# A change to a kernel

A Trainium2 kernel in raw Bass. Each change is traced through the code before it is run; then its result is given, and at the end why.

## The inputs

From the reference program:

~~~python
D_MODEL = 2048
BATCH = 1
SEQ = 512
DEPTH = 1
DEC_BATCH = 8
DEC_SEQ = 4
PAST_LEN = 4096
PAGE_SIZE = 128
D_RNN = D_MODEL // 2
RNN_HEADS = 8
RNN_HEAD_DIM = D_RNN // RNN_HEADS
RNN_CONV_W = 4
LRU_C = 8.0
D_CONV = D_MODEL // 2
CONV_W = 31
N_KEYS = 128
N_EXPERTS = N_KEYS * N_KEYS
PEER_HEADS = 8
PEER_TOPK = 16
D_KEY = 256
D_HALF = D_KEY // 2
PEER_BLOCK = 128
EPS = 1e-6
IN_COLS = 2 * D_RNN + 2 * D_CONV + 2 * D_MODEL
kernel_name = 'hawk_conformer_peer_hybrid_step'
_drawn_inputs = setup_inputs
def setup_inputs(seed: int = 0) -> dict:
    key = jax.random.key(seed)
    ks = jax.random.split(key, 32)
    nrm = jax.random.normal
    f32 = jnp.float32
    u_lam = jax.random.uniform(ks[10], (DEPTH, D_RNN), f32, 0.9, 0.999)
    sig_lam = u_lam ** (1.0 / LRU_C)
    lam = jnp.log(sig_lam) - jnp.log1p(-sig_lam)
    return {
        'x_prompt': nrm(ks[0], (BATCH, SEQ, D_MODEL), f32),
        'x_sample': nrm(ks[1], (DEC_BATCH, DEC_SEQ, D_MODEL), f32),
        'state_rnn_conv': nrm(ks[2], (DEPTH, DEC_BATCH, RNN_CONV_W - 1, D_RNN), f32),
        'state_rnn_h': 0.5 * nrm(ks[3], (DEPTH, DEC_BATCH, D_RNN), f32),
        'state_cm_conv': 0.5 * nrm(ks[4], (DEPTH, DEC_BATCH, CONV_W - 1, D_CONV), f32),
        'g_mix': 1.0 + 0.02 * nrm(ks[5], (DEPTH, D_MODEL), f32),
        'w_in': nrm(ks[6], (DEPTH, D_MODEL, IN_COLS), f32) * D_MODEL ** -0.5,
        'w_rconv': nrm(ks[7], (DEPTH, RNN_CONV_W, D_RNN), f32) * RNN_CONV_W ** -0.5,
        'b_rconv': 0.01 * nrm(ks[8], (DEPTH, D_RNN), f32),
        'w_r': nrm(ks[9], (DEPTH, RNN_HEADS, RNN_HEAD_DIM, RNN_HEAD_DIM), f32) * RNN_HEAD_DIM ** -0.5,
        'b_r': 0.01 * nrm(ks[11], (DEPTH, D_RNN), f32),
        'w_i': nrm(ks[12], (DEPTH, RNN_HEADS, RNN_HEAD_DIM, RNN_HEAD_DIM), f32) * RNN_HEAD_DIM ** -0.5,
        'b_i': 0.01 * nrm(ks[13], (DEPTH, D_RNN), f32),
        'lam': lam,
        'w_a': nrm(ks[14], (DEPTH, D_RNN, D_MODEL), f32) * D_RNN ** -0.5,
        'w_cconv': nrm(ks[15], (DEPTH, CONV_W, D_CONV), f32) * CONV_W ** -0.5,
        'b_cconv': 0.01 * nrm(ks[16], (DEPTH, D_CONV), f32),
        'ln_g': 1.0 + 0.02 * nrm(ks[17], (DEPTH, D_CONV), f32),
        'ln_b': 0.01 * nrm(ks[18], (DEPTH, D_CONV), f32),
        'w_b': nrm(ks[19], (DEPTH, D_CONV, D_MODEL), f32) * D_CONV ** -0.5,
        'w_out': nrm(ks[20], (DEPTH, D_MODEL, D_MODEL), f32) * D_MODEL ** -0.5,
        'g_ffn': 1.0 + 0.02 * nrm(ks[21], (DEPTH, D_MODEL), f32),
        'w_q': nrm(ks[22], (DEPTH, D_MODEL, PEER_HEADS * D_KEY), f32) * D_MODEL ** -0.5,
        'keys1': nrm(ks[23], (DEPTH, PEER_HEADS, N_KEYS, D_HALF), f32) * D_HALF ** -0.5,
        'keys2': nrm(ks[24], (DEPTH, PEER_HEADS, N_KEYS, D_HALF), f32) * D_HALF ** -0.5,
        'u_tab': nrm(ks[25], (DEPTH, N_EXPERTS, D_MODEL), f32) * D_MODEL ** -0.5,
        'v_tab': 0.25 * nrm(ks[26], (DEPTH, N_EXPERTS, D_MODEL), f32),
        'g_final': 1.0 + 0.02 * nrm(ks[27], (D_MODEL,), f32),
    }
def setup_inputs(seed=0):
    import zlib
    import numpy as np
    out = dict(_drawn_inputs(seed))
    spreads = {}
    factors = {'b_r': 21.518,
     'b_i': 8.0,
     'b_cconv': 4.781,
     'ln_g': 4.267,
     'ln_b': 7.125,
     'g_ffn': 3.164,
     'g_final': 7.938}
    for name, (base, spread) in spreads.items():
        noise = np.random.default_rng([zlib.crc32(name.encode()), seed]).standard_normal(out[name].shape)
        drawn = base * np.exp(spread * noise) if base else spread * noise
        out[name] = __import__('jax').numpy.asarray(drawn.astype(out[name].dtype))
    for name, factor in factors.items():
        out[name] = (out[name] * factor).astype(out[name].dtype)
    return out
~~~

## The kernel

This version passes the check below. Parts that the changes do not touch are left out, as marked.

~~~python
import concourse.bass as bass
from concourse import mybir
from contextlib import ExitStack
F32 = mybir.dt.float32
F32R = mybir.dt.float32r
I32 = mybir.dt.int32
U32 = mybir.dt.uint32
ALU = mybir.AluOpType
ACT = mybir.ActivationFunctionType
AX = mybir.AxisListType
P = 128
D = 2048
DC = D // P
CH = 1024
CC = CH // P
TP = 512
NB, NS = 8, 4
TS = NB * NS
T = TP + TS
TH = T // 2
TX = TP + P
NT = TX // P
RW, CW = 4, 31
RPAD = RW - 1 + NS
CPAD = CW - 1 + NS
RFLAT = RW - 1 + TP + NB * RPAD
CFLAT = CW - 1 + TP + NB * CPAD
SCAN = TP + NB * (NS + 1)
NK = 128
HEADS = 8
TOPK = 16
UNITS = 4 * HEADS + 2
SLOTS = 4
EPS = 1e-6
LRU_C = 8.0
LOW = -3.0e38
PAIR = ((0, 1), (2, 3))
NA, NBT = P + TS, 3 * P
COLS = (slice(NBT, T), slice(0, NBT))
WIDTH = (NA, NBT)
TILES = (slice(0, 2), slice(2, 5))
UNITS_A = HEADS + 2
UNITS_B = 3 * HEADS
ROWS_A = UNITS_A * TOPK
SLOTS_U, SLOTS_V = 3, 2
V_LAG = TOPK + 2
V_AHEAD = V_LAG + 1
TIDY = 19
STEPS_Q = {2: (0, 0), 3: (0, 4), 4: (4, 8), 5: (8, 10), 6: (10, 12), 7: (12, 14)}
LEAD = 2
USES_CC = 2 * CC
USES_G = 3 * DC // 2 + DC // 2 + HEADS
PER_CHUNK = 20 + CW + 4
ARENA_AT = 16512
ARENA = 53072
KP = 8
PIECE = KP * P
R_WR, R_BR, R_BRG, R_BIG, R_LAM = 0, 4, 5, 6, 7
R_WC, R_BC, R_LNG, R_LNB, R_GM = 8, 39, 40, 41, 42
R_SRC, R_SH, R_N = 44, 68, 76
E_RCP, E_CCP, E_HP, E_RCS, E_CCS, E_HS, E_N = 0, 3, 33, 34, 58, 90, 98
def steps_branch(m):
    return 14 + 6 * m, 20 + 6 * m
def steps_out(j):
    return 110 + 2 * j, 112 + 2 * j
def steps_query(h):
    return 144 + 4 * h, 148 + 4 * h
class Steps:
    def __init__(self, eng, sem):
        self.eng, self.sem, self.base, self.n = eng, sem, 0, 0
    def mark(self, ins):
        ins.then_inc(self.sem, 1)
        self.n += 1
    def link(self, ins, alone=False):
        self.mark(ins)
        self.eng.wait_ge(self.sem, self.base + self.n)
        if alone:
            part(self.eng)
    def before(self, back):
        self.eng.wait_ge(self.sem, self.base + self.n + 1 - back)
    def enter(self, i, per):
        self.start, self.per = self.base + self.n, per
        self.base, self.n = i * per + self.start, 0
    def leave(self, trips):
        assert self.n == self.per, (self.n, self.per)
        self.base, self.n = self.start + trips * self.per, 0
def part(eng):
    eng.nop(nofuse=True)
def hybrid_step(nc, x_prompt, x_sample, state_rnn_conv, state_rnn_h, state_cm_conv, g_mix, w_in,
                w_rconv, b_rconv, w_r, b_r, w_i, b_i, lam, w_a, w_cconv, b_cconv, ln_g, ln_b, w_b,
                w_out, g_ffn, w_q, keys1, keys2, u_tab, v_tab, g_final,
                y_prompt, y_sample, rc_p, h_p, cc_p, rc_s, h_s, cc_s):
    w_in_v = w_in.rearrange("l (k p) n -> p (l k) n", p=P)
    w_a_v = w_a.rearrange("l (k p) n -> p (l k) n", p=P)
    w_b_v = w_b.rearrange("l (k p) n -> p (l k) n", p=P)
    w_out_v = w_out.rearrange("l (k p) n -> p (l k) n", p=P)
    w_q_v = w_q.rearrange("l (k p) n -> p (l k) n", p=P)
    w_r_v = w_r.rearrange("l h i j -> i (l h) j")
    w_i_v = w_i.rearrange("l h i j -> i (l h) j")
    u_rows = u_tab.rearrange("l e d -> (l e) d")
    v_rows = v_tab.rearrange("l e d -> (l e) d")
    xs_rows = x_sample.rearrange("b s d -> (b s) d")
    xs_out = y_sample.rearrange("b s d -> (b s) d")
    with ExitStack() as ctx:
        def sb(name, n, dt=F32):
            return ctx.enter_context(nc.sbuf_tensor(name, [P, n], dt))
        def sem(name):
            return ctx.enter_context(nc.semaphore(name))
        sb("arena", ARENA)
        regions = []
        def region(at, n, dt=F32):
            regions.append(nc.alloc_sbuf_tensor_at(f"region{len(regions)}", [P, n], dt, offset=ARENA_AT + 4 * at))
            return regions[-1][:, :]
        o_w = 2 * DC * T
        o_2 = o_w + 8 * PIECE
        o_3 = o_2 + NT * D
        o_k = o_3 + NT * D
        o_f = o_k + 2048
        o_g = o_f + 2 * TX
        o_m = o_g + 1216
        xh = region(0, DC * T, F32R).rearrange("p (k t) -> p k t", t=T)
        xl = region(DC * T, DC * T, F32R).rearrange("p (k t) -> p k t", t=T)
        xh_f, xl_f = xh.bitcast(F32), xl.bitcast(F32)
        wlo_t = region(o_w, 4 * PIECE, F32R)
        whi_t = region(o_w + 4 * PIECE, 4 * PIECE, F32R)
        wlo = [wlo_t[:, s * PIECE:(s + 1) * PIECE] for s in range(4)]
        whi = [whi_t[:, s * PIECE:(s + 1) * PIECE] for s in range(4)]
        wraw = [region(o_w + s * PIECE, PIECE) for s in range(4)]
        whi_f = [whi[s].bitcast(F32) for s in range(4)]
        junk = region(0, D)
        xp = region(DC * T, DC * T).rearrange("p (k t) -> p k t", t=T)
        reg_d = region(o_2, NT * D)
        reg_c = region(o_3, NT * D)
        xt = reg_c.rearrange("p (t d) -> p t d", d=D)
        o_h = o_2 + 9896
        reg_h = region(o_h, 2 * CC * T + CC * E_N)
        ha = reg_h[:, 0:CC * T].rearrange("p (c t) -> p c t", t=T)
        dc = reg_h[:, CC * T:2 * CC * T].rearrange("p (c t) -> p c t", t=T)
        ex = reg_h[:, 2 * CC * T:2 * CC * T + CC * E_N].rearrange("p (c e) -> p c e", e=E_N)
        o_u = o_h + CC * T
        o_b = o_2 + 3072
        xa = region(0, 2 * D).rearrange("p (t d) -> p t d", d=D)
        xna = region(2 * D, 2 * D).rearrange("p (t d) -> p t d", d=D)
        sc_s = region(4 * D, 2 * 2 * NK).rearrange("p (n s k) -> p n s k", s=2, k=NK)
        merged = [region(2 * D, DC * NA).rearrange("p (m t) -> p m t", t=NA),
                  region(o_b, DC * NBT).rearrange("p (m t) -> p m t", t=NBT)]
        silu = [region(o_2 + 6032, CC * NA).rearrange("p (c t) -> p c t", t=NA),
                region(o_2, CC * NBT).rearrange("p (c t) -> p c t", t=NBT)]
        xnta = region(o_b, DC * NA).rearrange("p (k t) -> p k t", t=NA)
        xntb = [region(at, CC * NBT).rearrange("p (k t) -> p k t", t=NBT) for at in (o_2, o_h)]
        xnb = region(o_b, 3 * D).rearrange("p (t d) -> p t d", d=D)
        junk_n = [region(3 * D, D), region(o_h, D)]
        u_a = [region(at, D) for at in (o_w + 4 * PIECE, o_w + 6 * PIECE, o_u)]
        v_a = [region(at, D) for at in (o_u + D, o_u + 2 * D)]
        u_b = [region(at, D) for at in (o_w + 4 * PIECE, o_w + 6 * PIECE, o_u, 2 * D)]
        v_b = [region(at, D) for at in (o_u + D, o_u + 2 * D, 3 * D, o_2)]
        xfb = [region(at, D) for at in (o_w, o_w + 2 * PIECE, o_h)]
        xf = [xa[:, 0, :], xa[:, 1, :], xfb[0], xfb[1], xfb[2]]
        gffn = [region(o_u + 2 * D, D), region(o_2, D)]
        gfin = region(o_h + D, D)
        assert o_h + 2 * D <= o_u and o_u + 3 * D <= o_k and o_b + 3 * D <= o_h
        def xn_tile(u):
            return xna[:, u >> 3, :] if u < UNITS_A else xnb[:, (u - UNITS_A) >> 3, :]
        def xnt(g, k):
            return xnta[:, k, :] if g == 0 else xntb[k // CC][:, k % CC, :]
        def scores(u):
            if HEADS <= u < UNITS_A:
                return sc_s[:, u - HEADS]
            t, h = (3, u) if u < HEADS else divmod(u - UNITS_A, HEADS)
            return xp[:, 2 * h:2 * h + 2, t * P:(t + 1) * P]
        reg_k = region(o_k, 2048)
        reg_f = region(o_f, 2 * TX)
        reg_g = region(o_g, 1216)
        keysT = reg_k.rearrange("p (s h k) -> p s h k", s=2, h=HEADS)
        diag = reg_k.rearrange("p (k m) -> p k m", m=P)
        rows = reg_d[:, 0:CH]
        cmrows = reg_d[:, CH:3 * CH].rearrange("p (a n) -> p a n", a=2)
        krows = reg_d[:, 3 * CH:5 * CH].rearrange("p (s h d) -> p s h d", s=2, h=HEADS)
        at = [0]
        def cut(n):
            at[0] += n
            return reg_d[:, at[0] - n:at[0]]
        yg, ig = cut(T), cut(T)
        xcv, bb, hh, acc31, sums = cut(576), cut(SCAN), cut(SCAN), cut(TP), cut(TS)
        rg, th, t1, t2, cg = (cut(T) for _ in range(5))
        assert 3072 <= at[0] - 5 * T and at[0] == 6032
        xrpad, glupad, aa = cut(576), cut(816), cut(SCAN)
        cmT = cut(CC * NB * (CW - 1)).rearrange("p (c e) -> p c e", c=CC)
        assert at[0] <= o_h - o_2
        spare_gate = region(o_b + 3 * D, NBT)
        assert o_b + 3 * D + NBT <= o_h
        sg = [(reg_f[:, 0:NBT], reg_f[:, NBT:2 * NBT]), (reg_f[:, 2 * NBT:3 * NBT], spare_gate)]
        blockT = [reg_f[:, j * NBT:(j + 1) * NBT] for j in range(2)]
        atm = [0]
        reg_m = region(o_m, ARENA - o_m)
        def cutm(n):
            atm[0] += n
            return reg_m[:, atm[0] - n:atm[0]]
        w_all = cutm(UNITS * TOPK)
        idx_all = cutm(UNITS * TOPK).bitcast(I32)
        sel_t, ones, par_t, gw_t, small, iota_s = cutm(2 * P), cutm(P), cutm(CC * R_N), cutm(2 * P), cutm(96), cutm(16)
        assert atm[0] <= ARENA - o_m
        rows_out = reg_g[:, 0:CH]
        sel = sel_t.rearrange("p (s m) -> p s m", s=2)
        ident = sel[:, 0, :]
        par = par_t.rearrange("p (c r) -> p c r", r=R_N)
        gw = gw_t.rearrange("p (s j) -> p s j", s=2)
        cneg, cpos = small[:, 0:8], small[:, 8:16]
        sp_a, sp_b, sp_c, sp_d = (small[:, 16 + 8 * j:24 + 8 * j] for j in range(4))
        ssq, rstd, eps = small[:, 48:53], small[:, 56:61], small[:, 64:65]
        mask = small[:, 68:72]
        at2 = [0]
        def cutf(n, dt=None):
            at2[0] += n
            v = reg_g[:, at2[0] - n:at2[0]]
            return v if dt is None else v.bitcast(dt)
        eq = cutf(512)
        scur = eq[:, 0:256].rearrange("p (s k) -> p s k", s=2)
        swork, cwork = eq[:, 256:512].rearrange("p (s k) -> p s k", s=2), eq[:, 256:512]
        cand = cutf(256)
        top = cutf(32).rearrange("p (s k) -> p s k", s=2)
        topi = cutf(32, U32).rearrange("p (s k) -> p s k", s=2)
        topf = cutf(32).rearrange("p (s k) -> p s k", s=2)
        sv, si = cutf(16), cutf(16, U32)
        ab = cutf(32, U32).rearrange("p (s k) -> p s k", s=2)
        abf, ei = cutf(32), cutf(32).rearrange("p (s k) -> p s k", s=2)
        idx_u = [cutf(16, I32) for _ in range(2)]
        idx_v = [cutf(16, I32) for _ in range(2)]
        dots = [cutf(16) for _ in range(2)]
        gate = [cutf(16) for _ in range(2)]
        gel, ex16, nmax, esum, ersum = cutf(16), cutf(16), cutf(1), cutf(1), cutf(1)
        assert at2[0] <= 1216
        ps = ctx.enter_context(nc.psum_tensor("ps", [P, 4, 1024], F32))
        halves = [ps[:, j, :].rearrange("p (a n) -> p a n", a=2)[:, :, 0:TH] for j in range(4)]
        def bank(b):
            return ps[:, b // 2, 512 * (b % 2):512 * (b % 2) + 512]
        acc = [ps[:, 2 * j:2 * j + 2, :].rearrange("p a n -> p (a n)") for j in range(2)]
        const_ready = sem("const_ready")
        rows_in, cm_in, keys_in = sem("rows_in"), sem("cm_in"), sem("keys_in")
        x_in = [sem(f"x_in{t}") for t in range(NT)]
        ssq_ready, rms_sqrt, xn_ready = sem("ssq_ready"), sem("rms_sqrt"), sem("xn_ready")
        stagedT, staged_read = sem("stagedT"), sem("staged_read")
        xT_done, xT_act, xT_dve = sem("xT_done"), sem("xT_act"), sem("xT_dve")
        exp_lam, lam_abs, lru_ready = sem("exp_lam"), sem("lam_abs"), sem("lru_ready")
        w_landed = [sem(f"w_landed{s}") for s in range(4)]
        hi_ready = [sem(f"hi_ready{s}") for s in range(4)]
        lo_ready = [sem(f"lo_ready{s}") for s in range(4)]
        half_used = [sem(f"half_used{p}") for p in range(2)]
        x_again, x1_out, x1_back = sem("x_again"), sem("x1_out"), sem("x1_back")
        xp_ready, xb_again = sem("xp_ready"), sem("xb_again")
        gate_half, out_half, q_half = sem("gate_half"), sem("out_half"), sem("q_half")
        gw_landed = sem("gw_landed")
        xr_done, yr_done, ca_done, cb_done = sem("xr_done"), sem("yr_done"), sem("ca_done"), sem("cb_done")
        rgate_done, igate_done = sem("rgate_done"), sem("igate_done")
        xr_padded, yg_ready, xcv_ready = sem("xr_padded"), sem("yg_ready"), sem("xcv_ready")
        rg_ready, ig_ready, decay_ready = sem("rg_ready"), sem("ig_ready"), sem("decay_ready")
        beta2_ready, beta_ready, ha_ready = sem("beta2_ready"), sem("beta_ready"), sem("ha_ready")
        cg_ready, glu_ready, dc_ready = sem("cg_ready"), sem("glu_ready"), sem("dc_ready")
        mean_done, mean_read, centered = sem("mean_done"), sem("mean_read"), sem("centered")
        sq_ready, sq_used, sd_ready = sem("sq_ready"), sem("sq_used"), sem("sd_ready")
        scaled, silu_ready = sem("scaled"), sem("silu_ready")
        exT_done, exT_read = sem("exT_done"), sem("exT_read")
        ga_done, gb_done, ba_done, bb_done = sem("ga_done"), sem("gb_done"), sem("ba_done"), sem("bb_done")
        sga_ready, sgb_ready = sem("sga_ready"), sem("sgb_ready")
        a_gated, merged_ready = sem("a_gated"), sem("merged_ready")
        out_done = sem("out_done")
        outT_ready = [sem(f"outT_ready{j}") for j in range(2)]
        outX_done = [sem(f"outX_done{j}") for j in range(2)]
        x1_ready = [sem(f"x1_ready{j}") for j in range(2)]
        gffn_in, gfin_in = sem("gffn_in"), sem("gfin_in")
        q_done = sem("q_done")
        qT_ready = [sem(f"qT_ready{j}") for j in range(2)]
        s_done = [sem(f"s_done{j}") for j in range(2)]
        s_read = [sem(f"s_read{j}") for j in range(2)]
        s4_read = [sem(f"s4_read{j}") for j in range(2)]
        sc_zero = sem("sc_zero")
        ua_landed = [sem(f"ua_landed{s}") for s in range(SLOTS_U)]
        va_landed = [sem(f"va_landed{s}") for s in range(SLOTS_V)]
        ub_landed = [sem(f"ub_landed{s}") for s in range(SLOTS)]
        vb_landed = [sem(f"vb_landed{s}") for s in range(SLOTS)]
        dot_a, v_added, fold_done, fold_read = sem("dot_a"), sem("v_added"), sem("fold_done"), sem("fold_read")
        staged_scores, top_ready, exp_ready = sem("staged_scores"), sem("top_ready"), sem("exp_ready")
        routed, idx_copied = sem("routed"), sem("idx_copied")
        dot_b, gelu_ready, w_ready = sem("dot_b"), sem("gelu_ready"), sem("w_ready")
        diag_ready, v_used, acc_read = sem("diag_ready"), sem("v_used"), sem("acc_read")
        y_ready = sem("y_ready")
        out_p, out_a = sem("out_p"), sem("out_a")
        dve_step, pool_step = sem("dve_step"), sem("pool_step")
        pe_counts = [ca_done, cb_done, xr_done, yr_done, igate_done, ga_done, gb_done, ba_done, bb_done,
                     *outX_done, *s_done, *half_used, gate_half, out_half, out_half, q_half, q_half]
        act_counts = [rg_ready, ig_ready, cg_ready, sga_ready, sga_ready, sgb_ready, sgb_ready,
                      *outT_ready, *qT_ready, *s_read]
        dve_counts = [glu_ready, ha_ready, xcv_ready, merged_ready, merged_ready, a_gated, a_gated, w_ready,
                      *x1_ready, *s4_read]
        x1_d = nc.dram_tensor("x1_kept", (P, 3 * D), F32, kind="Internal").ap()
        block = ctx.enter_context(nc.Block())
        @block.sync
        def _(sp):
            for t in range(NT - 1):
                sp.dma_start(xt[:, t, :], x_prompt[0, t * P:(t + 1) * P, :]).then_inc(x_in[t], 16)
            for g in range(4):
                sp.dma_start(xt[g * TS:(g + 1) * TS, NT - 1, :], xs_rows).then_inc(x_in[NT - 1], 16)
            for r, src in [(R_WR, w_rconv[0]), (R_BR, b_rconv), (R_BRG, b_r), (R_BIG, b_i), (R_LAM, lam),
                           (R_WC, w_cconv[0]), (R_BC, b_cconv), (R_LNG, ln_g), (R_LNB, ln_b),
                           (R_GM, g_mix.rearrange("l (a n) -> (l a) n", n=CH)),
                           (R_SRC, state_rnn_conv.rearrange("l b j n -> (l b j) n")), (R_SH, state_rnn_h[0])]:
                sp.dma_start(rows[r:r + src.shape[0], :], src).then_inc(rows_in, 16)
            def piece(s, w, half, col, free):
                sp.wait_ge(*free)
                part(sp)
                cols = bass.ds(col, P) if not isinstance(col, int) else slice(col, col + P)
                sp.dma_start(wraw[s].rearrange("p (k n) -> p k n", n=P),
                             w[:, half * KP:(half + 1) * KP, cols]).then_inc(w_landed[s], 16)
            def block_of(pair, w, col, free0, free1):
                piece(PAIR[pair][0], w, 0, col, free0)
                piece(PAIR[pair][1], w, 1, col, free1)
            with sp.Fori(0, CC) as c:
                block_of(0, w_in_v, c * P, (half_used[0], c * 2 + 1), (ca_done, c + 1))
                block_of(1, w_in_v, c * P + CH, (half_used[1], c * 2 + 1), (cb_done, c + 1))
                sp.wait_ge(igate_done, c + 1)
                sp.dma_start(gw[:, 0, :], w_r_v[:, c, :]).then_inc(gw_landed, 16)
                sp.dma_start(gw[:, 1, :], w_i_v[:, c, :]).then_inc(gw_landed, 16)
                block_of(0, w_in_v, c * P + 2 * CH, (half_used[0], c * 2 + 2), (xr_done, c + 2))
                block_of(1, w_in_v, c * P + 3 * CH, (half_used[1], c * 2 + 2), (yr_done, c + 2))
            sp.wait_ge(ca_done, CC + 1)
            sp.wait_ge(cb_done, CC + 1)
            def branch_pieces(i, g, freed):
                m, q = i * 2 + DC * g, i * 4 + 2 * DC * g
                block_of(0, w_in_v, i * 2 * P + 4 * CH, *freed[0:2])
                block_of(1, w_in_v, i * 2 * P + (4 * CH + D), *freed[2:4])
                piece(0, w_a_v, 0, i * 2 * P, (gate_half, q + 2))
                piece(1, w_b_v, 0, i * 2 * P, (ga_done, m + 2))
                block_of(1, w_in_v, i * 2 * P + (4 * CH + P), (gate_half, q + 3), (gb_done, m + 2))
                block_of(0, w_in_v, i * 2 * P + (4 * CH + D + P), (ba_done, m + 2), (bb_done, m + 2))
                piece(2, w_a_v, 0, i * 2 * P + P, (gate_half, q + 4))
                piece(3, w_b_v, 0, i * 2 * P + P, (ga_done, m + 3))
            def branch_weights(g, freed):
                branch_pieces(0, g, freed)
                with sp.Fori(1, DC // 2) as i:
                    m, q = i * 2 + DC * g, i * 4 + 2 * DC * g
                    branch_pieces(i, g, ((gate_half, q + 1), (gb_done, m + 1), (ba_done, m + 1), (bb_done, m + 1)))
            def out_weights(g, between):
                end = DC * (g + 1) + 1
                block_of(0, w_out_v, 0, (gate_half, 2 * DC * (g + 1) + 1), (gb_done, end))
                between()
                block_of(1, w_out_v, P, (ba_done, end), (bb_done, end))
                with sp.Fori(1, DC // 2) as i:
                    for j in range(2):
                        n = i * 2 + (DC * g + j + 1)
                        block_of(j, w_out_v, i * 2 * P + j * P, (out_half, n), (out_done, n))
            def query_weights(g):
                for j in range(2):
                    n = DC * (g + 1) + 1 + j
                    block_of(j, w_q_v, j * P, (out_half, n), (out_done, n))
                with sp.Fori(1, HEADS) as i:
                    for j in range(2):
                        n = i * 2 + (DC * g + j + 1)
                        block_of(j, w_q_v, i * 2 * P + j * P, (q_half, n), (q_done, n))
            def no_load():
                pass
            def rows_of_b():
                sp.wait_ge(gb_done, 2 * DC + 1)
                for t in range(3):
                    sp.dma_start(xp[:, :, t * P:(t + 1) * P],
                                 x_prompt[0, t * P:(t + 1) * P, :].rearrange("p (k n) -> p k n", n=P)
                                 ).then_inc(xb_again, 16)
# ... lines 367 to 389 left out
        def _(pool):
# ... lines 391 to 411 left out
            def gather(rows_ap, slot, landed, idx, k):
                part(pool)
                pool.indirect_dma_start(out=slot, out_offset=None, in_=rows_ap,
                                        in_offset=bass.IndirectOffsetOnAxis(ap=idx[:, k:k + 1], axis=0)
                                        ).then_inc(landed, 16)
            def low(slots, n):
                for s in slots:
                    pool.wait_ge(hi_ready[s], n + 1)
                    nc.gpsimd.tensor_tensor(wlo[s], wraw[s], whi_f[s], ALU.subtract).then_inc(lo_ready[s], 1)
# ... lines 421 to 427 left out
            pool.wait_ge(exT_read, 1)
            for p in range(ROWS_A + V_AHEAD):
                if p < ROWS_A:
                    if p % TOPK == 0:
                        pool.wait_ge(routed, p // TOPK + 1)
                    if p >= SLOTS_U:
                        pool.wait_ge(dot_a, p - SLOTS_U + 1)
                    gather(u_rows, u_a[p % SLOTS_U], ua_landed[p % SLOTS_U], idx_all, p)
                v = p - V_AHEAD
                if v >= 0:
                    if v >= SLOTS_V:
                        pool.wait_ge(v_added, v - SLOTS_V + 1)
                    gather(v_rows, v_a[v % SLOTS_V], va_landed[v % SLOTS_V], idx_all, v)
            def u_row(u, parity, k):
                s = k % SLOTS
                pool.wait_ge(dot_b, u * TOPK + (k + 1))
                gather(u_rows, u_b[s], ub_landed[s], idx_u[parity], k)
            def v_row(v, parity, k):
                s = k % SLOTS
                pool.wait_ge(v_used, v * TOPK + (k - SLOTS + 1 + TOPK))
                gather(v_rows, v_b[s], vb_landed[s], idx_v[parity], k)
            def v_indices(v, parity):
                nc.gpsimd.tensor_copy(idx_v[parity], idx_all[:, bass.ds(v * TOPK + ROWS_A, TOPK)]).then_inc(idx_copied, 1)
                pool.wait_ge(idx_copied, v + 1)
# ... lines 452 to 471 left out
        def _(act):
            for s in act_counts:
                act.sem_inc(s, 1)
            def high(slots, use):
                for s in slots:
                    act.wait_ge(w_landed[s], use * 16 + 16)
                    nc.scalar.activation(whi[s], wraw[s], ACT.Copy).then_inc(hi_ready[s], 1)
            def sum_squares(t, x, n):
                act.wait_ge(ssq_ready, n * NT + t)
                nc.scalar.activation(junk, x[:, t, :], ACT.Square, accum_out=ssq[:, t:t + 1]).then_inc(ssq_ready, 1)
            def root(n, tiles=slice(0, NT)):
                act.wait_ge(ssq_ready, (2 * NT if n > 1 else 0) + tiles.stop)
                nc.scalar.activation(rstd[:, tiles], ssq[:, tiles], ACT.Sqrt, bias=eps, scale=1.0 / D).then_inc(rms_sqrt, 1)
# ... lines 485 to 518 left out
            def one(ap, c):
                return ap[:, c:c + 1] if isinstance(c, int) else ap[:, bass.ds(c, 1)]
# ... lines 521 to 555 left out
            def a_gate(g, m):
                n, row = WIDTH[g], DC * g + m
                act.wait_ge(ga_done, row + 2)
                act.wait_ge(merged_ready, row + 1)
                nc.scalar.activation(sg[row % 2][0][:, 0:n], bank(4 * (row % 2))[:, 0:n], ACT.Sigmoid).then_inc(sga_ready, 1)
            def b_gate(g, m):
                n, row = WIDTH[g], DC * g + m
                act.wait_ge(gb_done, row + 2)
                nc.scalar.activation(sg[row % 2][1][:, 0:n], bank(4 * (row % 2) + 1)[:, 0:n], ACT.Sigmoid).then_inc(sgb_ready, 1)
            sqb = (th, t2)
            def norm_squares(g):
                for c in range(CC):
                    act.wait_ge(centered, g * CC + c + 1)
                    if c >= 2:
                        act.wait_ge(sq_used, g * CC + c - 1)
                    nc.scalar.activation(sqb[c % 2][:, COLS[g]], dc[:, c, COLS[g]], ACT.Square).then_inc(sq_ready, 1)
            def norm_root(g):
                act.wait_ge(sq_used, g * CC + CC)
                nc.scalar.activation(rg[:, COLS[g]], bank(3)[:, 0:WIDTH[g]], ACT.Sqrt, bias=eps,
                                     scale=1.0 / CH).then_inc(sd_ready, 1)
            def norm_silu(g):
                for c in range(CC):
                    act.wait_ge(scaled, g * CC + c + 1)
                    nc.scalar.activation(silu[g][:, c, :], dc[:, c, COLS[g]], ACT.Silu, scale=par[:, c, R_LNG:R_LNG + 1],
                                         bias=par[:, c, R_LNB:R_LNB + 1]).then_inc(silu_ready, 1)
# ... lines 581 to 612 left out
            def widen(g, j):
                if g == 0:
                    nc.scalar.activation(blockT[j][:, 0:P], bank(j)[:, 0:P], ACT.Copy)
                    return nc.scalar.activation(
                        blockT[j][:, P:2 * P].rearrange("p (g t) -> p g t", g=4),
                        bank(j)[:, P:NA].unsqueeze(1).to_broadcast([P, 4, TS]), ACT.Copy)
                return nc.scalar.activation(blockT[j], bank(j)[:, 0:NBT], ACT.Copy)
            def out_block(g, j):
                act.wait_ge(out_done, DC * g + j + 3)
                act.wait_ge(outX_done[j % 2], CC * g + j // 2 + 1)
                widen(g, j % 2).then_inc(outT_ready[j % 2], 1)
# ... lines 624 to 637 left out
            def channels_out(g):
                for k in range(0, DC, 2):
                    act.wait_ge(xT_done, DC * (g + 1) + k + 1)
                    nc.scalar.activation(xnt(g, k), bank(4 + k % 4)[:, 0:WIDTH[g]], ACT.Copy).then_inc(xT_act, 1)
            def head(g, h):
                for j in range(2):
                    act.wait_ge(q_done, DC * g + h * 2 + (j + 3))
                    act.wait_ge(s_done[j], HEADS * g + h + 1)
                    widen(g, j).then_inc(qT_ready[j], 1)
                for j in range(2):
                    act.wait_ge(s_done[j], HEADS * g + h + 2)
                    if g == 0:
                        nc.scalar.activation(xp[:, 2 * h + j, NBT:TP], bank(2 + j)[:, 0:P], ACT.Copy).then_inc(s_read[j], 1)
                    else:
                        nc.scalar.activation(xp[:, 2 * h + j, 0:NBT], bank(2 + j)[:, 0:NBT], ACT.Copy).then_inc(s_read[j], 1)
            def stage_scores(u):
                act.wait_ge(routed, u)
                if u < HEADS or u >= UNITS_A:
                    h = u if u < HEADS else HEADS + (u - UNITS_A) % HEADS
                    for j in range(2):
                        act.wait_ge(s_read[j], h + 2)
                else:
                    for j in range(2):
                        act.wait_ge(s4_read[j], HEADS + 1)
                part(act)
                nc.scalar.activation(scur, scores(u), ACT.Copy).then_inc(staged_scores, 1)
            def exponents(u):
                act.wait_ge(top_ready, u + 1)
                nc.scalar.activation(ex16, sv, ACT.Exp, bias=nmax, accum_out=esum).then_inc(exp_ready, 1)
            def gelu_unit(u, dotted, n):
                act.wait_ge(dotted, n)
                act.wait_ge(w_ready, u + 1)
                nc.scalar.activation(gel, dots[u % 2], ACT.Gelu_apprx_tanh).then_inc(gelu_ready, 1)
            def expert_steps(first, end):
                for p in range(first, end):
                    u, k = divmod(p, TOPK)
                    if k == 0 and 0 < u <= UNITS_A:
                        gelu_unit(u - 1, dot_a, p)
                    if k == 3 and u < UNITS_A:
                        stage_scores(u + 1)
                        exponents(u + 1)
            def diagonals(v):
                act.wait_ge(w_ready, UNITS_A + v + 2)
                for k in range(TOPK):
                    act.wait_ge(v_used, v * TOPK + (k + 1))
                    part(act)
                    nc.scalar.activation(diag[:, k, :], ident, ACT.Copy,
                                         scale=w_all[:, ROWS_A + v * TOPK + k:ROWS_A + v * TOPK + k + 1]).then_inc(diag_ready, 1)
# ... lines 686 to 707 left out
            for h in range(HEADS):
                head(1, h)
                expert_steps(*steps_query(h))
            expert_steps(steps_query(HEADS)[0], ROWS_A + V_LAG)
            def final_squares(t):
                act.wait_ge(ssq_ready, 2 * NT + t)
                nc.scalar.activation(xp[:, :, 0:P], xf[t].rearrange("p (k n) -> p k n", n=P), ACT.Square,
                                     accum_out=ssq[:, t:t + 1]).then_inc(ssq_ready, 1)
# ... lines 716 to 734 left out
        def _(dve):
# ... lines 736 to 773 left out
            def bs(ap):
                return ap.rearrange("p (b s) -> p b s", s=NS)
# ... lines 776 to 821 left out
            def low(pair, use):
                for s in PAIR[pair]:
                    dve.wait_ge(hi_ready[s], use + 1)
                    tt(wlo[s], wraw[s], whi_f[s], ALU.subtract).then_inc(lo_ready[s], 1)
            def long_conv(c, prod, other, splits=()):
                def tap(k):
                    return par[:, c, R_WC + k:R_WC + k + 1]
# ... lines 829 to 862 left out
            def norm_center(g):
                dve.wait_ge(mean_done, g + 1)
                ts_(t1[:, COLS[g]], bank(3)[:, 0:WIDTH[g]], -1.0 / CH, None, ALU.mult).then_inc(mean_read, 1)
                dve.wait_ge(mean_read, g + 1)
                for c in range(CC):
                    tt(dc[:, c, COLS[g]], dc[:, c, COLS[g]], t1[:, COLS[g]], ALU.add).then_inc(centered, 1)
            def norm_scale(g):
                dve.wait_ge(sd_ready, g + 1)
                link(nc.vector.reciprocal(cg[:, COLS[g]], rg[:, COLS[g]]))
                for c in range(CC):
                    tt(dc[:, c, COLS[g]], dc[:, c, COLS[g]], cg[:, COLS[g]], ALU.mult).then_inc(scaled, 1)
            def merge(g, m):
                n, row = WIDTH[g], DC * g + m
                ga_, gb_ = sg[row % 2][0][:, 0:n], sg[row % 2][1][:, 0:n]
                dve.wait_ge(sga_ready, row + 3)
                dve.wait_ge(ba_done, row + 2)
                tt(ga_, bank(4 * (row % 2) + 2)[:, 0:n], ga_, ALU.mult).then_inc(a_gated, 1)
                dve.wait_ge(sgb_ready, row + 3)
                dve.wait_ge(bb_done, row + 2)
                link(tt(gb_, bank(4 * (row % 2) + 3)[:, 0:n], gb_, ALU.mult))
                tt(merged[g][:, m, :], ga_, gb_, ALU.add).then_inc(merged_ready, 1)
# ... lines 884 to 896 left out
            def add_rows(g, j):
                dve.wait_ge(outX_done[j % 2], CC * g + j // 2 + 2)
                if g == 0:
                    col = xa[:, :, j * P:(j + 1) * P]
                    tt(col, col, bank(2 + j % 2)[:, 0:2 * P].rearrange("p (t n) -> p t n", n=P),
                       ALU.add).then_inc(x1_ready[j % 2], 1)
                else:
                    tt(xp[:, j, 0:NBT], xp[:, j, 0:NBT], bank(2 + j % 2)[:, 0:NBT], ALU.add).then_inc(x1_ready[j % 2], 1)
# ... lines 905 to 917 left out
            def channels_out(g):
                for k in range(1, DC, 2):
                    dve.wait_ge(xT_done, DC * (g + 1) + k + 1)
                    nc.vector.tensor_copy(xnt(g, k), bank(4 + k % 4)[:, 0:WIDTH[g]]).then_inc(xT_dve, 1)
            def fifth_tile(h):
                for j in range(2):
                    dve.wait_ge(s_done[j], h + 2)
                    dve.wait_ge(s4_read[j], h + 1)
                    own = sc_s[:, h % 2, j, :]
                    stt(out=own, in0=bank(6 + j)[:, 0:P], scalar=mask[:, h // 2:h // 2 + 1], in1=own,
                        op0=ALU.mult, op1=ALU.add).then_inc(s4_read[j], 1)
            def top16(vals, spare, out_v, out_i):
                part(dve)
                link(nc.vector.max(out_v[:, 0:8], vals), alone=True)
                mark(nc.vector.max_index(out_i[:, 0:8], out_v[:, 0:8], vals))
                link(nc.vector.match_replace(spare, out_v[:, 0:8], vals, LOW), alone=True)
                link(nc.vector.max(out_v[:, 8:16], spare), alone=True)
                link(nc.vector.max_index(out_i[:, 8:16], out_v[:, 8:16], spare))
# ... lines 936 to 960 left out
            def expert_weights(u):
                dve.wait_ge(gelu_ready, u + 1)
                dve.wait_ge(routed, u + 1)
                tt(w_all[:, u * TOPK:(u + 1) * TOPK], gel, gate[u % 2], ALU.mult).then_inc(w_ready, 1)
            def dot_row(p):
                u, s = p // TOPK, p % SLOTS_U
                dve.wait_ge(ua_landed[s], 16 * (p // SLOTS_U + 1))
                stt(out=u_a[s], in0=u_a[s], scalar=1.0, in1=xn_tile(u), op0=ALU.mult, op1=ALU.mult,
                    accum_out=dots[u % 2][:, p % TOPK:p % TOPK + 1]).then_inc(dot_a, 1)
            def value_row(v):
                u, s = v // TOPK, v % SLOTS_V
                dve.wait_ge(va_landed[s], 16 * (v // SLOTS_V + 1))
                dve.wait_ge(w_ready, u + 2)
                if v:
                    dve.wait_ge(v_added, v)
                stt(out=xf[u >> 3], in0=v_a[s], scalar=w_all[:, v:v + 1], in1=xf[u >> 3],
                    op0=ALU.mult, op1=ALU.add).then_inc(v_added, 1)
            def expert_steps(first, end):
                for p in range(first, end):
                    u, k = divmod(p, TOPK)
                    if p < ROWS_A:
                        dot_row(p)
                    if k == 1 and 0 < u <= UNITS_A:
                        expert_weights(u - 1)
                    if k == 3 and u < UNITS_A:
                        route(u + 1)
                    if p >= V_LAG:
                        value_row(p - V_LAG)
            dve.wait_ge(x_again, 16 * 5)
            for j in range(DC):
# ... lines 991 to 1012 left out
            for h in range(HEADS):
                expert_steps(*steps_query(h))
            expert_steps(steps_query(HEADS)[0], ROWS_A + V_LAG)
            dve.wait_ge(fold_done, 1)
            nc.vector.tensor_copy(xf[1][0:TS, :], acc[1][0:TS, :]).then_inc(fold_read, 1)
            def dot(u, k):
                s = k % SLOTS
                dve.wait_ge(ub_landed[s], u * (16 * TOPK // SLOTS) + 16 * (k // SLOTS + 1))
                stt(out=u_b[s], in0=u_b[s], scalar=1.0, in1=xn_tile(UNITS_A + u), op0=ALU.mult,
                    op1=ALU.mult, accum_out=dots[u % 2][:, k:k + 1]).then_inc(dot_b, 1)
            def add_unit(v):
                dve.wait_ge(v_used, v * TOPK + 2 * TOPK)
                dve.wait_ge(acc_read, v + 2)
                tile_v = xfb[v >> 3]
                tt(tile_v, tile_v, acc[v % 2], ALU.add).then_inc(acc_read, 1)
            def normalised(tiles, n):
                dve.wait_ge(rms_sqrt, n)
                link(nc.vector.reciprocal(rstd[:, tiles], rstd[:, tiles]))
                for t in range(tiles.start, tiles.stop):
                    stt(out=xf[t], in0=xf[t], scalar=rstd[:, t:t + 1], in1=gfin,
                        op0=ALU.mult, op1=ALU.mult).then_inc(y_ready, 1)
# ... lines 1034 to 1049 left out
        def _(pe):
# ... lines 1051 to 1151 left out
            def xp_of(g):
                return lambda k: xp[:, k, COLS[g]]
            def ha_of(g):
                return lambda k: ha[:, k, COLS[g]]
            def silu_of(g):
                return lambda k: silu[g][:, k, :]
            def merged_of(g):
                return lambda k: merged[g][:, k, :]
            def xnt_of(g):
                return lambda k: xnt(g, k)
            def gate_a(g, i, n):
                row = i * 2 + (DC * g + n)
                pe.wait_ge(sga_ready, row + 1)
                product(bank(4 * n), PAIR[n], i * 3 + (USES_CC + USES_G * g + n), g, xp_of(g), gate_half).then_inc(ga_done, 1)
            def gate_b(g, i, n):
                row = i * 2 + (DC * g + n)
                pe.wait_ge(sgb_ready, row + 1)
                product(bank(4 * n + 1), PAIR[1 - n], i * 3 + (USES_CC + USES_G * g + 2 * n), g, xp_of(g), gate_half).then_inc(gb_done, 1)
            def branch_a(g, i, n):
                row = i * 2 + (DC * g + n)
                pe.wait_ge(a_gated, row + 1)
                product(bank(4 * n + 2), PAIR[n][0:1], i * 3 + (USES_CC + USES_G * g + n + 1), g, ha_of(g)).then_inc(ba_done, 1)
            def branch_b(g, i, n, ready=None):
                row = i * 2 + (DC * g + n)
                pe.wait_ge(merged_ready, row + 1)
                product(bank(4 * n + 3), PAIR[n][1:2], i * 3 + (USES_CC + USES_G * g + n + 1), g, silu_of(g), ready=ready).then_inc(bb_done, 1)
            def branch_pair(g, i):
                for n in range(2):
                    gate_a(g, i, n)
                    gate_b(g, i, n)
                    branch_a(g, i, n)
                    branch_b(g, i, n)
            def norm_mean(g):
                for c in range(CC):
                    last = mm(bank(3)[:, 0:WIDTH[g]], ones, dc[:, c, COLS[g]], start=(c == 0), stop=(c == CC - 1))
                last.then_inc(mean_done, 1)
            def norm_squares(g):
                sqb = (th, t2)
                for c in range(CC):
                    pe.wait_ge(sq_ready, g * CC + c + 1)
                    last = mm(bank(3)[:, 0:WIDTH[g]], ones, sqb[c % 2][:, COLS[g]], start=(c == 0), stop=(c == CC - 1))
                    last.then_inc(sq_used, 1)
# ... lines 1194 to 1236 left out
            def back_to_tokens(g, j):
                pe.wait_ge(outT_ready[j % 2], CC * g + j // 2 + 2)
                pe.wait_ge(x1_ready[j % 2], CC * g + j // 2 + 1)
                for t in range(2 + g):
                    last = tr(bank(2 + j % 2)[:, t * P:(t + 1) * P], blockT[j % 2][:, t * P:(t + 1) * P], ident)
                last.then_inc(outX_done[j % 2], 1)
            def score(g, h, j):
                pe.wait_ge(qT_ready[j], HEADS * g + h + 2)
                pe.wait_ge(s_read[j], HEADS * g + h + 1)
                pe.wait_ge(s4_read[j], (h if g == 0 else HEADS) + 1)
                for t in range(2 + g):
                    out = bank(6 + j)[:, 0:P] if g == 0 and t == 1 else bank(2 + j)[:, t * P:(t + 1) * P]
                    last = mm(out, blockT[j][:, t * P:(t + 1) * P], keysT[:, j, h, :], start=True, stop=True)
                last.then_inc(s_done[j], 1)
# ... lines 1251 to 1282 left out
            with pe.Fori(0, UNITS_B // 2) as i:
                for n in range(2):
                    v = i * 2 + n
                    pe.wait_ge(acc_read, v + 1)
                    for k in range(TOPK):
# ... lines 1288 to 1290 left out
                        for b in range(4):
                            last = mm(acc[n][:, b * 512:(b + 1) * 512], diag[:, k, :],
                                      v_b[s][:, b * 512:(b + 1) * 512], start=(k == 0), stop=(k == TOPK - 1))
                        last.then_inc(v_used, 1)
_INS = ['x_prompt', 'x_sample', 'state_rnn_conv', 'state_rnn_h', 'state_cm_conv', 'g_mix', 'w_in',
        'w_rconv', 'b_rconv', 'w_r', 'b_r', 'w_i', 'b_i', 'lam', 'w_a', 'w_cconv', 'b_cconv', 'ln_g',
        'ln_b', 'w_b', 'w_out', 'g_ffn', 'w_q', 'keys1', 'keys2', 'u_tab', 'v_tab', 'g_final']
_OUTS = [(1, TP, D), (NB, NS, D), (1, 1, RW - 1, CH), (1, 1, CH), (1, 1, CW - 1, CH),
         (1, NB, RW - 1, CH), (1, NB, CH), (1, NB, CW - 1, CH)]
def kernel(**inputs):
# ... lines 1301 to 1305 left out
    for name in _INS:
        a = _np.ascontiguousarray(inputs[name])
        arrays[f"in_{name}_dram"] = a
        args.append(nc.dram_tensor(f"in_{name}_dram", a.shape, mybir.dt.from_np(a.dtype), kind="ExternalInput").ap())
    for i, shape in enumerate(_OUTS):
        args.append(nc.dram_tensor(f"out_{i}_dram", shape, F32, kind="ExternalOutput").ap())
# ... lines 1312 to 1315 left out
~~~

## The check

Each version is built for the chip and then run in the instruction-level simulator with its race detector on. The run must end, and the outputs must be finite and agree with the reference within bounds. A version can fail by a data race, a semaphore race, a deadlock, NaN or inf, wrong values, a read of memory that it has not written, or a refusal by the build. The simulator fills memory that was never written with NaN and refuses most reads of bytes that still belong to an earlier tile. The race detector takes semaphore waits and drains, with what follows from them, as order. Queue order serves between TensorE's matmuls and transposes, except in the row-tile case below; on another engine it does not order a compute instruction's write after an earlier compute instruction's read, whatever the distance. It also counts as data races, when nothing orders them, two engines on one PSUM bank and 32-partition quadrant, reads included; two matmuls from different row tiles of one tiling mode into one bank and quadrant; and two Pool instructions in which different Q7 cores both read or both write the same 16 partitions, the cores being counted from each operand's start partition. A wait on an engine's compute instruction covers its earlier compute instructions. Most reads of SBUF or PSUM bytes last written under another tensor's name are refused, padding included.

## Change 1, to the kernel above

~~~diff
--- before.py
+++ after.py
@@ -42,9 +42,9 @@
 UNITS_A = HEADS + 2
 UNITS_B = 3 * HEADS
 ROWS_A = UNITS_A * TOPK
-SLOTS_U, SLOTS_V = 3, 2
+SLOTS_U, SLOTS_V = 2, 3
 V_LAG = TOPK + 2
-V_AHEAD = V_LAG + 1
+V_AHEAD = V_LAG - 1
 TIDY = 19
 STEPS_Q = {2: (0, 0), 3: (0, 4), 4: (4, 8), 5: (8, 10), 6: (10, 12), 7: (12, 14)}
 LEAD = 2
@@ -150,10 +150,10 @@
         xntb = [region(at, CC * NBT).rearrange("p (k t) -> p k t", t=NBT) for at in (o_2, o_h)]
         xnb = region(o_b, 3 * D).rearrange("p (t d) -> p t d", d=D)
         junk_n = [region(3 * D, D), region(o_h, D)]
-        u_a = [region(at, D) for at in (o_w + 4 * PIECE, o_w + 6 * PIECE, o_u)]
-        v_a = [region(at, D) for at in (o_u + D, o_u + 2 * D)]
-        u_b = [region(at, D) for at in (o_w + 4 * PIECE, o_w + 6 * PIECE, o_u, 2 * D)]
-        v_b = [region(at, D) for at in (o_u + D, o_u + 2 * D, 3 * D, o_2)]
+        u_a = [region(at, D) for at in (o_w + 4 * PIECE, o_w + 6 * PIECE)]
+        v_a = [region(at, D) for at in (o_u, o_u + D, o_u + 2 * D)]
+        u_b = [region(at, D) for at in (o_w + 4 * PIECE, o_w + 6 * PIECE, 2 * D, 3 * D)]
+        v_b = [region(at, D) for at in (o_u, o_u + D, o_u + 2 * D, o_2)]
         xfb = [region(at, D) for at in (o_w, o_w + 2 * PIECE, o_h)]
         xf = [xa[:, 0, :], xa[:, 1, :], xfb[0], xfb[1], xfb[2]]
         gffn = [region(o_u + 2 * D, D), region(o_2, D)]
~~~

### Trace

1. Hunks in order.
   - Constants: `SLOTS_U, SLOTS_V` go from 3, 2 to 2, 3, and `V_AHEAD` from 19 to 17. They touch the Pool and DVE group A loops, `ua_landed` (3 to 2 semaphores) and `va_landed` (2 to 3).
   - `u_a` loses `o_u`; `v_a` gains it as slot 0.
   - `u_b[2]`, `u_b[3]` become 2D and 3D. `v_b[0..2]` become `o_u`, `o_u + D`, `o_u + 2 * D`. `v_b[3]` stays at `o_2`.

2. Does the u ring of two hold? Pool has `if p >= SLOTS_U: pool.wait_ge(dot_a, p - SLOTS_U + 1)`. Trips p=0 and 1 do not wait. At p=2, `dot_a>=1` means row 0 has been read (slot 0). At p=80, `dot_a>=79` means row 78 is done, same slot. At p=159, `dot_a>=158` covers row 157, slot 1. DVE waits for `16 * (p // SLOTS_U + 1)`: row 2 needs 32 on `ua_landed[0]`, row 159 needs 1280 on `ua_landed[1]`, its 80th gather. Each slot has its own semaphore and one gather in flight, so no partial counts mix, which the Trainium skill's DMA page warns about. Closed.

3. Does the v ring of three hold? Pool gathers `v = p - V_AHEAD`. At p=17, v=0 goes to `o_u`; p=18 gives v=1; p=19 gives v=2, none waiting on `v_added`. At p=20, v=3 waits `v_added>=1`, so value row 0 has left slot 0. At p=176, v=159 waits `v_added>=157`, so row 156 (156%3=0=159%3) is read. `range(ROWS_A + V_AHEAD)` ends at 176, so v ends at exactly 159. DVE needs 16*(159//3+1)=864 on `va_landed[0]`, the 54th gather of rows 0,3,...,159. Closed.

4. Can Pool and DVE wait on each other? DVE step p reads u row p and v row p-18. Pool issues v row p-18 at its trip p-1, before trip p. Pool trip p needs `dot_a>=p-1`, DVE step p-2, and `v_added>=p-19`, value row p-20, also step p-2. Each wait points to an earlier trip. `routed` for trip 16 is 2, from `route(u + 1)` at DVE step 3. At v=0, idx columns are covered by `routed>=1`. DVE ends at step 177 with value row 159. No cycle.

5. Does a v gather reach `o_u + D` or `o_u + 2 * D` (old dc, ex, `gffn[0]`) earlier? Before, v=0 used `o_u + D` at p=19 after `dot_a>=17`; now v=1 uses it at p=18 after `dot_a>=18-2+1=17`. Before, v=1 used `o_u + 2 * D` at p=20 after `dot_a>=18`; now v=2 does at p=19 after `dot_a>=18`. The gating counts are equal. `o_u` itself was written at p=2 and is now first written at p=17, later. The ex part is preceded by `pool.wait_ge(exT_read, 1)`. No earlier write arises.

6. Do `u_b[2]` (2D) and `u_b[3]` (3D) hit live `xna`? `xn_tile` reads tile 1 at 3D through unit 9, p=159. Pool's last v gather waits `v_added>=157`, value row 156 at DVE step 174, after `dot_row(159)`. A wait on an engine's compute instruction covers its earlier compute instructions, so all `xna` reads and all `u_a` in-place writes are ordered for gathers following that loop. The B prologue's calls are left out; if they stand after the loop, this closes. The old `u_b[0]` was the slot of row 159 itself, so the prologue already had to follow that dot.

7. Do `v_b[0..2]` overwrite `v_a` rows still being read? Rows 159, 157, 158 sit at `o_u`, `o_u + D`, `o_u + 2 * D`. Before, `v_b[0]` needed row 158 and `v_b[1]` row 159; now `v_b[0]` itself needs row 159. Where a B u gather precedes, `pool.wait_ge(dot_b, u * TOPK + (k + 1))` beyond its initial counts needs a B `dot`, which DVE issues after value row 159. The initial counts and the order of these calls are left out, so this is not settled from print; nothing printed shows a gap.

8. Other users of the moved bytes: `gfin` ends at `o_h + 2 * D <= o_u`; `xfb[2]` is at `o_h`; `xntb[1]` spans 3072 from `o_h`, below `o_h + 4352`. `xa` ends at 2D and `sc_s` begins at 4D. In B, `u_b` and `v_b` are pairwise disjoint. Each slot is filled whole by its gather under its own name before `dot` or the matmul reads it. Dtypes and operand kinds are unchanged. `assert o_u + 3 * D <= o_k` still bounds the area. How `TIDY` is used is left out.

9. Weighing: the ring, lead and addresses change consistently. The riskiest new access is the first `v_b[0]` gather onto `o_u` after value row 159, resting on `dot_b` order; next is `u_b[3]` onto `xna`, closed by `pool.wait_ge(v_added, v - SLOTS_V + 1)`. A pass is forecast, with a residual data race risk in the left-out B prologue.

Verdict before the run: it passes the check (chance of passing: 86 in 100).

### Result

The version passed the check. It also gave the right result on a Trainium2 chip.

## Why change 1 passed

A near version failed with a data race:

~~~text
RaceCondition: Single-core race (core 0)
WRITE(region33_82) without proper synchronization with prior op WRITE(region28_77) that updates va_landed0 to 864, but this WRITE only waited on va_landed0 >= 848. Both are SDMA packets (numbered per (queue, engine) ring, over the whole run, in the order their producers registered them): prior is packets on SWDGE queue 0 (qPoolDynamic) engines 0,1,2,3,4,5,6,7,8,9,10,11,12,13,14,15 (#328 on engine 0); current is packets on SWDGE queue 0 (qPoolDynamic) engines 0,1,2,3,4,5,6,7,8,9,10,11,12,13,14,15 (#331 on engine 0): same ring (engine 0), but no packet from #328 up to (not including) #331 carrie [cut]
[cut]
~~~

From that version to this one:

~~~diff
--- before.py
+++ after.py
@@ -153,6 +153,6 @@
         u_a = [region(at, D) for at in (o_w + 4 * PIECE, o_w + 6 * PIECE)]
         v_a = [region(at, D) for at in (o_u, o_u + D, o_u + 2 * D)]
-        u_b = [region(at, D) for at in (o_w + 4 * PIECE, o_w + 6 * PIECE, o_u, 2 * D)]
-        v_b = [region(at, D) for at in (o_u + D, o_u + 2 * D, 3 * D, o_2)]
+        u_b = [region(at, D) for at in (o_w + 4 * PIECE, o_w + 6 * PIECE, 2 * D, 3 * D)]
+        v_b = [region(at, D) for at in (o_u, o_u + D, o_u + 2 * D, o_2)]
         xfb = [region(at, D) for at in (o_w, o_w + 2 * PIECE, o_h)]
         xf = [xa[:, 0, :], xa[:, 1, :], xfb[0], xfb[1], xfb[2]]
~~~

The weakest place is the start of group B. The last `v_a` gather, v=159, lands in slot 159%3=0, which is `o_u`. Pool gates it with `pool.wait_ge(v_added, v - SLOTS_V + 1)`, that is 157, so only value row 156 is proved: 16*(156//3+1)=848 on `va_landed[0]`. Row 159 itself needs 864.

The near version kept `o_u` as `u_b[2]`. Its message gives exactly 864 against 848. Counting the `region` calls, region28 is `v_a[0]` and region33 is `u_b[2]`. An early group B u gather therefore overwrote `o_u` while row 159 could still be landing. In the kernel before the change, `o_u` was `u_a[2]`, last holding row 158. The last v gather there waited for `v_added` 158, whose DVE step 175 follows that dot.

The passing version puts `u_b[2]`, `u_b[3]` at 2D and 3D, both in `xna`. Its last read is `dot_row(159)`, before value row 156 at step 174, so `v_added>=157` covers it. `o_u` now goes to `v_b[0]`, whose gather likely comes after group B dots; those calls are left out.

The rule is in the message and the Trainium skill's DMA page: one ring does not order two DMA writes; the completion semaphore does.

The trace in hindsight. Step 6 decided it: the first group B u gathers need nothing beyond `v_added>=157`, and the `xna` reads and `u_a` writes precede value row 156. Step 7 placed row 159 at `o_u`, the fact behind the near failure, but applied it only to `v_b[0]`; the trace never said that u gathers at `o_u` would have raced. Steps 6 and 7 rested on the left-out prologue, and step 8 left `TIDY` open. The pass settles the doubt in step 7 for the checker: `v_b[0]` is ordered after row 159. The separate chip run gave the right result.

To carry over. When ring depths change and a later phase reuses the ring's addresses, work out which slot the last gather fills and what the issuing queue has waited for. Reuse early only bytes whose last gather or compute access that wait, or a drain, covers: one DMA ring does not order two writes.
